# A change to a kernel

A Trainium2 kernel in raw Bass. Each change is traced through the code before it is run; then its result is given, and at the end why.

## The inputs

From the reference program:

~~~python
D_MODEL = 1024
BATCH = 1
SEQ = 512
DEPTH = 2
DEC_BATCH = 8
DEC_SEQ = 8
PAST_LEN = 256
PAGE_SIZE = 128
D_MIX = D_MODEL
D_A = D_MIX // 2
H_A = 8
DH_A = D_A // H_A
CHUNK = 128
D_B = D_MIX - D_A
H_B = 4
DV = D_B // H_B
DK = DV // 2
D_QK = H_B * 2 * DK
D_IN = 2 * D_A + 2 * D_QK + D_B
Q_BLOCK = 128
ATTN_SCALE = DK ** -0.5
NEG_INF = -1e30
N_GROUPS = 4
E_PER = 4
N_EXP = N_GROUPS * E_PER
TOP_K = 2
D_E = 256
EPS = 1e-6
kernel_name = "hymba_chunkmlp_diffattn_hmoe_step"
_drawn_inputs = setup_inputs
def setup_inputs(seed: int = 0) -> dict:
    key = jax.random.key(seed)
    ks = jax.random.split(key, 26)
    n_pages = PAST_LEN // PAGE_SIZE
    n_used = DEC_BATCH * n_pages
    n_pool = n_used + n_used // 4
    f = jnp.float32
    nrm = lambda k, shape, s: jax.random.normal(k, shape, f) * s
    gain = lambda k, shape: 1.0 + 0.02 * jax.random.normal(k, shape, f)
    page_table = jax.random.permutation(ks[4], n_pool)[:n_used].reshape(DEC_BATCH, n_pages).astype(jnp.int32)
    return {
        "x_prompt": nrm(ks[0], (BATCH, SEQ, D_MODEL), 1.0),
        "x_sample": nrm(ks[1], (DEC_BATCH, DEC_SEQ, D_MODEL), 1.0),
        "cache_k": nrm(ks[2], (DEPTH, n_pool, PAGE_SIZE, H_B, 2 * DK), 1.0),
        "cache_v": nrm(ks[3], (DEPTH, n_pool, PAGE_SIZE, H_B, DV), 1.0),
        "page_table": page_table,
        "norm1_g": gain(ks[5], (DEPTH, D_MODEL)),
        "w_in": nrm(ks[6], (DEPTH, D_MODEL, D_IN), D_MODEL ** -0.5),
        "a_vnorm_g": gain(ks[7], (DEPTH, D_A)),
        "a_ws": nrm(ks[8], (DEPTH, H_A, CHUNK, CHUNK), CHUNK ** -0.5),
        "a_bs": 1.0 + nrm(ks[9], (DEPTH, H_A, CHUNK), 0.02),
        "qn_g": gain(ks[10], (DEPTH, DK)),
        "kn_g": gain(ks[11], (DEPTH, DK)),
        "lam_q1": nrm(ks[12], (DEPTH, DK), 0.1),
        "lam_k1": nrm(ks[13], (DEPTH, DK), 0.1),
        "lam_q2": nrm(ks[14], (DEPTH, DK), 0.1),
        "lam_k2": nrm(ks[15], (DEPTH, DK), 0.1),
        "b_onorm_g": gain(ks[16], (DEPTH, DV)),
        "w_out": nrm(ks[17], (DEPTH, D_MIX, D_MODEL), D_MIX ** -0.5),
        "norm2_g": gain(ks[18], (DEPTH, D_MODEL)),
        "router_g": nrm(ks[19], (DEPTH, D_MODEL, N_GROUPS), D_MODEL ** -0.5),
        "router_e": nrm(ks[20], (DEPTH, D_MODEL, N_EXP), D_MODEL ** -0.5),
        "w_gate": nrm(ks[21], (DEPTH, N_EXP, D_MODEL, D_E), D_MODEL ** -0.5),
        "w_up": nrm(ks[22], (DEPTH, N_EXP, D_MODEL, D_E), D_MODEL ** -0.5),
        "w_down": nrm(ks[23], (DEPTH, N_EXP, D_E, D_MODEL), D_E ** -0.5),
    }
def setup_inputs(seed=0):
    import zlib
    import numpy as np
    out = dict(_drawn_inputs(seed))
    spreads = {}
    factors = {'a_vnorm_g': 8.108, 'a_bs': 9.624, 'b_onorm_g': 2.966, 'norm2_g': 4.162}
    for name, (base, spread) in spreads.items():
        noise = np.random.default_rng([zlib.crc32(name.encode()), seed]).standard_normal(out[name].shape)
        drawn = base * np.exp(spread * noise) if base else spread * noise
        out[name] = __import__('jax').numpy.asarray(drawn.astype(out[name].dtype))
    for name, factor in factors.items():
        out[name] = (out[name] * factor).astype(out[name].dtype)
    return out
~~~

## The kernel

This version passes the check below. Parts that the changes do not touch are left out, as marked.

~~~python
import math
from contextlib import ExitStack, contextmanager
import numpy as np
import concourse.bass as bass
from concourse import mybir
ALU = mybir.AluOpType
ACT = mybir.ActivationFunctionType
AX = mybir.AxisListType
F32 = mybir.dt.float32
BF16 = mybir.dt.bfloat16
P = 128
L = 2
D = 1024
KD = D // P
NT = 5
TP = 4
TOK = NT * P
NB, NS = 8, 8
NROW = NB * NS
H = 4
# ... lines 21 to 24 left out
E, G, EG = 16, 4, 4
# ... lines 26 to 29 left out
W = 512
HALF = KD // 2
PIECE = HALF * W
RING = 6
# ... lines 34 to 38 left out
EXTRA = 2 * (TP * P + NROW) // P - 1
# ... lines 40 to 50 left out
NPAR = _at
C_ID, C_CAUSAL, C_BATCH, C_SPREAD, C_FIRST = (slice(i * P, (i + 1) * P) for i in range(5))
NC32 = 8 * P + NT * 4 + 24
C_TRI = slice(5 * P, 7 * P)
C_IOTA = slice(7 * P, 8 * P)
C_ROWS = slice(8 * P, 8 * P + NT * 4)
# ... lines 57 to 59 left out
B_SWAP, B_SWAP_CAUSAL = slice(2 * P, 3 * P), slice(3 * P, 4 * P)
PAIRS = NB // 2
B_SAMPLE = slice(4 * P, 4 * P + PAIRS * NROW)
B_ONES, B_BEFORE, B_FOLD = (slice(4 * P + PAIRS * NROW + i * P, 4 * P + PAIRS * NROW + (i + 1) * P) for i in range(3))
NC16 = 7 * P + PAIRS * NROW
# ... lines 65 to 70 stand in the diff
        self.answers, self.begin = answers, start
        Count.every.append(self)
    def step(self, loop):
        if self.answers:
            return self.answers.step(loop)
# ... lines 76 to 82 stand in the diff
        out = local
        for n in names:
            if self.step(n):
# ... lines 86 to 97 stand in the diff
    after = {c: c.local for c in Count.every}
    with eng.Else():
        for c in before:
# ... lines 101 to 114 stand in the diff
    def others():
        with turns(eng, "extra") as q:
            only_if(eng, n_extra > q * 2 + 2, lambda: pair("x", q * 2 + 2, q), **moved)
# ... lines 118 to 124 stand in the diff
    with eng.Fori(0, TURNS[name]) as i:
        Count.loops.append((name, i, TURNS[name]))
        yield i
        Count.loops.pop()
    for c in Count.every:
        if c in before and c.local != before[c]:
# ... lines 131 to 137 stand in the diff
        def count(name, start=0, answers=None):
            return Count(ctx.enter_context(nc.semaphore(name)), name, totals, start, answers)
        h_rows = nc.dram_tensor("h_rows", [TOK, D], F32).ap()
        y_rows = nc.dram_tensor("y_rows", [2 * TOK, D], F32).ap()
        x = sb("x", [P, NT, D])
        ring = sb("ring", [P, RING, PIECE])
        hT_cols = sb("hT", [P, KD * TOK])
# ... lines 145 to 149 left out
        cat_cols = sb("cat", [P, KD * TOK])
# ... lines 151 to 157 left out
        qk = sb("qk", [P, 2 * H * TOK])
        qT, kT = (qk[:, i * H * TOK:(i + 1) * H * TOK].rearrange("p (h t) -> p h t", h=H) for i in range(2))
        hn2 = qk[:, :].rearrange("p (t n) -> p t n", t=NT)
        par = sb("par", [P, NPAR])
# ... lines 162 to 167 stand in the diff
        oS = sb("oS", [P, W])
        fold = sb("fold", [P, 64])
        c32 = sb("c32", [P, NC32])
        c16 = sb("c16", [P, NC16], BF16)
        st = sb("st", [P, 640])
        lg = sb("lg", [P, NT, 20])
        cmpA = cat_cols[:, 0:NT * NR * EG].rearrange("p (n j) -> p n j", j=EG)
        cmpB = cat_cols[:, 512:512 + NT * NR * EG].rearrange("p (n j) -> p n j", j=EG)
        sil = cat_cols[:, 1024:1536].rearrange("p (b f) -> p b f", b=2)
        act_sb = cat_cols[:, 1536:2048].rearrange("p (b f) -> p b f", b=2)
        actT = cat_cols[:, 2048:2560].rearrange("p (b f t) -> p b f t", b=2, f=2)
# ... lines 179 to 185 stand in the diff
        M = sb("M", [P, NT * E], BF16)
        placed = cat_cols[:, 3840:4240].rearrange("p (i n) -> p i n", i=5)
        gates = cat_cols[:, 4240:4320].rearrange("p (t e) -> p t e", t=NT)
        igat = sb("igat", [P, E + EXTRA + 2], mybir.dt.uint32)
        isca = sb("isca", [P, E + EXTRA], mybir.dt.uint32)
        icur = sb("icur", [P, 2, 2], mybir.dt.uint32)
        flags = sb("flags", [P, 16], mybir.dt.int32)
        half = sb("half", [P, 64])
        pages = sb("pages", [1, NB * PAGES], mybir.dt.int32)
        ps = ctx.enter_context(nc.psum_tensor("ps", [P, 8, 512], F32))
        stat = {}
# ... lines 197 to 206 left out
        full = {u: count(f"full_{u}") for u in FIRST}
        read = {u: count(f"read_{u}", 1, full[u]) for u in FIRST}
        def bank(u, k=0):
            return ps[:, FIRST[u] + k, :]
        landed = [count(f"landed_{s}") for s in range(RING)]
        piece_used = count("piece_used", CREDIT)
        x_in = [count(f"x_in{t}") for t in range(NT)]
        c32_in, c16_in = count("c32_in"), count("c16_in")
        par_in, ws_in = count("par_in"), count("ws_in")
        kc_in, vc_in = ([count(f"{n}_in{b}") for b in range(2)] for n in ("kc", "vc"))
        kc_used, vc_used = count("kc_used", 2), count("vc_used", 2)
        pages_in = count("pages_in")
        k_stored, va_stored, v_stored, stored = count("k_stored"), count("va_stored"), count("v_stored"), count("stored")
        act_s, dve_s, pool_s = count("act_s"), count("dve_s"), count("pool_s")
        dve_c, pool_c = count("dve_c"), count("pool_c")
        pool_passed = ctx.enter_context(nc.semaphore("pool_passed"))
        x_ready = count("x_ready", NT)
        h_stored = count("h_stored")
        hs_in = [count(f"hs_in{b}") for b in range(2)]
        hs_used = [count(f"hs_used{b}", 1) for b in range(2)]
# ... lines 227 to 233 stand in the diff
        GROUPS += [range(E + 4 * i, E + 4 * i + 4) for i in range(EXTRA // 4)]
        EXTRA_AT = {"e": W_LAYER, "x": W_LAYER + 2 * PER_EXPERT}
        INDEX_AT = {0: 2, 1: 3, 2: 4, 5: 5, 7: 6}
        UP_AT = [N_DENSE + max(3 * n - 1, 0) for n in range(E)]
# ... lines 238 to 257 left out
        def extra_slots(eng, name):
            eng.wait_ge(*dve_s.at("flags"))
            eng.sem_inc(passed[name], 1)
            return eng.value_load(flags[0:1, 0:1], min_val=0, max_val=EXTRA)
        @block.sync
# ... lines 263 to 279 stand in the diff
                    sp.dma_start(ring[:, SLOT[i], :], d["w"][bass.DynSlice(l * W_LAYER + PIECE_AT[i], 1), :, :].rearrange("a p n -> (a p) n")
                                 ).then_inc(*landed[SLOT[i]].inc("w", i, by=16))
                n_extra = extra_slots(sp, "sp")
                def load(key, b, number, q):
                    e = sp.value_load(flags[0:1, bass.DynSlice(number + 1, 1)] if key == "x" else flags[0:1, number + 1:number + 2], min_val=0, max_val=E - 1)
                    for j in range(PER_EXPERT):
                        i = EXTRA_AT[key] + b * PER_EXPERT + j
                        sp.wait_ge(piece_used.sem, l * PER_LAYER + q * (2 * PER_EXPERT) + (i - RING + 1 + CREDIT))
                        sp.dma_start(ring[:, SLOT[i], :],
                                     d["w"][bass.DynSlice(l * W_LAYER + e * PER_EXPERT + (N_DENSE + j), 1), :, :].rearrange("a p n -> (a p) n")
                                     ).then_inc(*landed[SLOT[i]].inc("w", i, by=16))
                extras(sp, n_extra, load, arrivals=landed)
            for t in range(NT):
                n = NROW if t == TP else P
                sp.wait_ge(x_ready.sem, L * NT + t + 1)
                sp.dma_start(d["ys"] if t == TP else d["yp"][t * P:(t + 1) * P, :], x[0:n, t, :]).then_inc(*stored.inc(by=16))
            sp.wait_ge(stored.sem, stored.now())
            sp.wait_ge(*v_stored.at("v"))
            sp.wait_ge(*va_stored.at("va"))
            sp.wait_ge(*k_stored.at("k"))
        @block.gpsimd
        def _(pool):
            nc.gpsimd.memset(half[:, :], -0.5).then_inc(*pool_c.inc())
            pool.dma_start(pages[:, :], d["pages"]).then_inc(*pages_in.inc(by=16))
            def wait(sem, value):
# ... lines 305 to 312 stand in the diff
            def cache_load(b, l, buffer, table, arrived, used, view):
                wait(used.sem, l * NB + (b + 1))
                for g in range(PAGES):
                    page = pool.value_load(pages[0:1, b * PAGES + g:b * PAGES + g + 1], min_val=0, max_val=NPOOL - 1)
                    pool.dma_start(buffer(b % 2, g), view(d[table][bass.DynSlice(l * NPOOL + page, 1)])).then_inc(*arrived[b % 2].inc("kv", b, by=16))
            def keys_load(b, l):
# ... lines 319 to 333 stand in the diff
                for t in range(NT):
                    wait(*dve_s.at("ssk", t))
                    rsqrt(stat["rsk"][:, 8 * t:8 * t + 8], stat["ssk"][:, 8 * t:8 * t + 8], 8, DK, ("rsk", t))
                wait(*dve_s.at("k", NT - 1))
                pool.dma_start(d["kp"][bass.DynSlice(l, 1), :, :, :].rearrange("a t p n -> (a p) t n"), kva[:, 0:TP, :]).then_inc(*k_stored.inc(by=16))
                pool.dma_start(d["ks"][bass.DynSlice(l, 1), :, :].rearrange("a p n -> (a p) n"), kva[0:NROW, TP, :]).then_inc(*k_stored.inc("k", by=16))
                for t in (TP - 1, TP):
                    wait(*read[f"S{t % 2}"].at("z", "v", t))
                pool.dma_start(d["vp"][bass.DynSlice(l, 1), :, :, :].rearrange("a t p n -> (a p) t n"), v[:, 0:TP, :]).then_inc(*v_stored.inc(by=16))
                pool.dma_start(d["vs"][bass.DynSlice(l, 1), :, :].rearrange("a p n -> (a p) n"), v[0:NROW, TP, :]).then_inc(*v_stored.inc("v", by=16))
                for t in range(NT):
                    wait(*dve_s.at("ssq", t))
# ... lines 346 to 349 left out
                def gate_root(t):
                    wait(*act_s.at("ssa", t))
                    rsqrt(stat["rsa"][:, t:t + 1], stat["ssa"][:, t:t + 1], 1, W, ("rsa", t))
                def head_root(t):
                    wait(*dve_s.at("sso", t))
# ... lines 355 to 367 left out
                wait(*dve_s.at("va", NT - 1))
                pool.dma_start(d["cvs"][bass.DynSlice(l, 1), :, :].rearrange("a p n -> (a p) n"), kva[0:NROW, TP, :]).then_inc(*va_stored.inc("va", by=16))
# ... lines 370 to 372 left out
                for t in range(NT):
                    wait(*act_s.at("ss2", t))
                    rsqrt(stat["rs"][:, t:t + 1], stat["ss"][:, t:t + 1], 1, D, ("rs2", t))
                def gather(b, index, key, landed):
                    if key[0] in "ex":
                        wait(*hs_used[b].at("tr", *key))
                    else:
                        wait(*hs_used[b].at("tr", *(key if key[0] == "m" else ("m", E - 2 + b)), less=int(key[0] == "m")))
                    pool.indirect_dma_start(hs[:, b, :], None, h_rows, bass.IndirectOffsetOnAxis(index, 0),
                                            bounds_check=TOK - 1, oob_is_err=False).then_inc(*landed.inc("hs", *key, by=16))
                def scatter(b, index, key, landed):
                    wait(*read["O"].at("down", *key))
                    pool.indirect_dma_start(y_rows, bass.IndirectOffsetOnAxis(index, 0), y_sb[:, b, :], None,
                                            bounds_check=2 * TOK - 1, oob_is_err=False).then_inc(*landed.inc("y", *key, by=16))
                wait(*h_stored.at("h", NT - 1))
                def gather_main(m):
                    wait(*dve_s.at("idx", min(g for g, es in enumerate(GROUPS) if m in es)))
                    gather(m % 2, igat[:, m:m + 1], ("m", m), hs_in[m % 2])
                for m in range(3):
                    gather_main(m)
                for n in range(E):
                    if n + 3 < E:
                        gather_main(n + 3)
                    if n == E - 2:
                        wait(*dve_s.at("flags"))
                        wait(*dve_s.at("idx", len(GROUPS) - 1))
                        n_extra = pool.value_load(flags[0:1, 0:1], min_val=0, max_val=EXTRA)
                    if n >= E - 2:
                        def first_extra():
                            gather(b, igat[:, E + b:E + b + 1], ("x0", b), hs_inx[b])
# ... lines 403 to 408 stand in the diff
                            return table[:, number + E + more:number + E + more + 1]
                        nc.gpsimd.tensor_copy(icur[:, b, c:c + 1], table[:, bass.DynSlice(number + (E + more), 1)]).then_inc(*pool_c.inc())
                        wait(pool_c.sem, pool_c.now())
                        return icur[:, b, c:c + 1]
                    def next_in():
                        gather(b, rows_at(igat, 2, 0), (key, b), hs_inx[b])
                    wait(*read["O"].at("down", key, b))
                    scatter(b, rows_at(isca, 0, 1), (key, b), y_outx[b])
                    only_if(pool, n_extra > number + 2, next_in, uncounted=hs_inx)
                extras(pool, n_extra, move, uncounted=[*hs_inx, *y_outx])
        ATT = [(i, h) for i in range(TP) for h in range(H)]
        @block.tensor
        def _(pe):
            pending = []
            def mm(out, lhsT, rhs, start=True, stop=True, inc=None, tr=False, loose=False):
                if tr:
                    ins = pe.transpose(out, lhsT, rhs)
                else:
                    ins = pe.matmul(out, lhsT, rhs, start=start, stop=stop, skip_group_check=loose)
                if inc:
                    ins.then_inc(*inc)
                elif pending:
                    c, label = pending.pop(0)
                    ins.then_inc(*c.inc(*label))
            def claim(u):
                pe.wait_ge(read[u].sem, full[u].now(1))
            def turn_rows(stage, t, ready):
                rows = hn2[:, t, :] if stage == "h2" else hn[:, t % 2, :]
                pe.wait_ge(*ready)
                for hf in range(2):
                    u = f"T{hf}"
                    claim(u)
                    for j in range(HALF):
                        k = hf * HALF + j
                        mm(bank(u)[:, j * P:(j + 1) * P], rows[:, k * P:(k + 1) * P], ident, tr=True,
                           inc=full[u].inc(stage, t, hf) if j == HALF - 1 else None)
# ... lines 445 to 452 stand in the diff
                    for t in range(NT):
                        u = f"S{t % 2}"
                        if c > 0:
                            claim(u)
                        else:
# ... lines 458 to 460 left out
                            for hf in range(2):
                                pe.wait_ge(*read[f"T{hf}"].at("h1", t, hf))
# ... lines 463 to 686 left out
                def down(b, key, i):
# ... lines 688 to 717 left out
                n_extra = extra_slots(pe, "pe")
                def slot(key, b, number, q):
                    i = EXTRA_AT[key] + b * PER_EXPERT
                    pe.reg_add(gathered[b], gathered[b], 16)
                    turn_in(b, (key, b), (hs_inx[b].sem, pe.snap(gathered[b])))
# ... lines 723 to 729 left out
        def _(act):
            def store_rows(t):
                act.wait_ge(*dve_s.at("hn2", t))
                act.dma_start(h_rows[t * P:(t + 1) * P, :], hn2[:, t, :]).then_inc(*h_stored.inc("h", t, by=16))
            scratch = {"ss1": o_sb[:, :, :].rearrange("p a n -> p (a n)"), "ss2": sqj[:, :, :].rearrange("p a n -> p (a n)")}
# ... lines 735 to 744 stand in the diff
                    act.wait_ge(x_ready.sem, l * NT + (t + 1))
                    square("ss1", t)
                for t in range(3):
                    square_first(t)
                def evacuate(name, dst):
                    for t in range(NT):
                        u = f"S{t % 2}"
                        act.wait_ge(*full[u].at("z", name, t))
                        if name in "kq":
# ... lines 754 to 757 left out
                            nc.scalar.activation(sqj[:, t % 2, :], bank(u), ACT.Square).then_inc(*act_s.inc("sq", name, t))
# ... lines 759 to 794 left out
                def probs(n):
# ... lines 796 to 799 left out
                    for m in range(2):
                        c = 2 * (n % 4) + m
                        ins = nc.scalar.activation(e_sb[:, n % 2, m, 0:(i + 1) * P], bank(f"S{n % 2}", m)[:, 0:(i + 1) * P], ACT.Exp,
# ... lines 803 to 814 left out
                def sample_turned(g, u):
                    act.wait_ge(*full[u].at("pT", g))
                    for c in range(2):
                        ins = nc.scalar.copy(aTs[:, c, :, :, c * NS:(c + 1) * NS],
# ... lines 819 to 847 left out
                nc.scalar.activation(lg[:, :, :], lg[:, :, :], ACT.Exp).then_inc(*act_s.inc("lgexp"))
                def silu(b, key):
                    act.wait_ge(*full[f"S{b}"].at("gu", *key))
                    nc.scalar.activation(sil[:, b, :], bank(f"S{b}")[:, 0:DE], ACT.Silu).then_inc(*act_s.inc("sil", *key))
                def act_turned(b, key):
                    act.wait_ge(*full["J"].at("actT", *key))
                    nc.scalar.copy(actT[:, b, :, :], bank("J")[:, 0:2 * P].rearrange("p (f t) -> p f t", f=2)).then_inc(*read["J"].inc("actT", *key))
                def result(b, key, reused):
                    act.wait_ge(*full["O"].at("down", *key))
                    if reused:
                        act.wait_ge(*y_out[b].at("y", "m", E - 2 + b if key[0] in "ex" else key[1] - 2))
                    nc.scalar.copy(y_sb[:, b, :], ps[:, 6:8, :].rearrange("p a n -> p (a n)")).then_inc(*read["O"].inc("down", *key))
# ... lines 860 to 866 left out
                n_extra = extra_slots(act, "act")
                def slot(key, b, number, q):
                    silu(b, (key, b))
                    act_turned(b, (key, b))
                    result(b, (key, b), True)
# ... lines 872 to 888 stand in the diff
            def link(ins):
# ... lines 890 to 901 stand in the diff
                        dve.wait_ge(x_in[t].sem, 16)
                    dve.wait_ge(*pool_c.at(stage_r, t))
                    vec.tensor_scalar(hn2[:, t, :] if stage == "h2" else hn[:, t % 2, :], x[:, t, :], stat["rs"][:, t:t + 1], None, ALU.mult).then_inc(*dve_s.inc("hn" + stage[1], t))
                def turned(t):
                    for hf in range(2):
                        dve.wait_ge(*full[f"T{hf}"].at(stage, t, hf))
                        g = par[:, PAR[gain]][:, hf * HALF:(hf + 1) * HALF].unsqueeze(2).to_broadcast([P, HALF, P])
                        vec.tensor_tensor(hT[:, hf * HALF:(hf + 1) * HALF, t * P:(t + 1) * P],
                                          bank(f"T{hf}").rearrange("p (j t) -> p j t", j=HALF), g, ALU.mult).then_inc(*read[f"T{hf}"].inc(stage, t, hf))
                return scaled, turned
            def norm_rows(stage, stage_r, gain):
                scaled, turned = norm_tile(stage, stage_r, gain)
                for t in range(NT + 1):
                    if t < NT:
                        scaled(t)
                    if t >= 1:
                        turned(t - 1)
            def groups(ap, n, w):
                return ap.rearrange("p (n w) -> p n w", n=n)
            def wide(ap, n, w):
# ... lines 922 to 930 stand in the diff
                for i in range(2):
                    link(vec.tensor_tensor(tmp[:, i * DK:(i + 1) * DK], lam[:, 2 * i * DK:(2 * i + 1) * DK], lam[:, (2 * i + 1) * DK:(2 * i + 2) * DK], ALU.mult))
                vec.tensor_reduce(stat["lam"][:, 0:2], groups(tmp[:, 0:2 * DK], 2, DK), AX.X, ALU.add).then_inc(*dve_s.inc("lamdot"))
                link(vec.memset(hn[:, :, :], 0.0))
                def sums(name, t):
                    dve.wait_ge(*act_s.at("sq", name, t))
                    if name == "q":
                        dve.wait_ge(dve_c.sem, dve_c.now())
                    vec.tensor_reduce(stat["ssk"][:, 8 * t:8 * t + 8], groups(sqj[:, t % 2, :], 8, DK), AX.X, ALU.add).then_inc(*dve_s.inc("ss" + name, t))
                for t in range(NT):
                    sums("k", t)
                for t in range(NT):
                    dve.wait_ge(*pool_c.at("rsk", t))
# ... lines 944 to 946 left out
                    vec.tensor_tensor(z, z, across(par[:, PAR["kn"]], 8, DK), ALU.mult).then_inc(*dve_s.inc("k", t))
                for t in range(NT):
                    sums("q", t)
                for t in range(NT):
                    dve.wait_ge(*pool_c.at("rsq", t))
# ... lines 952 to 957 left out
                def sample_queries():
                    for m in range(2):
                        for c in range(2):
                            r, at = slice(m * DK, (m + 1) * DK), 2 * NS * c + NS * m
                            ins = vec.tensor_copy(qS[r, :, :, at:at + NS].rearrange("p (g c) h t -> p c g h t", c=2)[:, c],
                                                  qT[r, :, TP * P:TP * P + NROW].rearrange("p h (g c t) -> p c g h t", c=2, t=NS)[:, c])
                    ins.then_inc(*dve_s.inc("qS"))
# ... lines 965 to 1017 left out
                        vec.tensor_tensor(groups(o, H, DV), groups(bank("O"), H, DV), wide(stat["r0"][:, 4 * (t % 2):4 * (t % 2) + 4], H, DV), ALU.mult
                                          ).then_inc(*read["O"].inc("o", t))
# ... lines 1020 to 1039 left out
                    vec.tensor_scalar(out, src, par[:, PAR["on"]], par[:, PAR["keep"]], ALU.mult, ALU.mult).then_inc(*read[u].inc("oT", t))
# ... lines 1041 to 1050 left out
                def add_out(n, t):
                    u = f"S{n}"
                    dve.wait_ge(*full[u].at("y", n, t))
                    cols = x[:, t, n * W:(n + 1) * W]
# ... lines 1055 to 1083 left out
                scaled, turned = norm_tile("h2", "rs2", "g2")
# ... lines 1085 to 1095 left out
                dve.wait_ge(*full["O"].at("logits"))
                vec.tensor_copy(lg[:, :, :], bank("O")[:, 0:NT * 20].rearrange("p (t n) -> p t n", t=NT)).then_inc(*read["O"].inc("logits"))
                dve.wait_ge(*read["O"].at("logits"))
# ... lines 1099 to 1102 left out
                cols = lg[:, :, :].rearrange("p t (s j) -> p (t s) j", j=EG)
# ... lines 1104 to 1107 left out
                first = c32[:, C_FIRST][:, 0:EG * EG].rearrange("p (j i) -> p j i", j=EG).unsqueeze(1).to_broadcast([P, sets, EG, EG])
                link(vec.tensor_tensor(B4, B4, first, ALU.mult))
                link(vec.tensor_tensor(A, A, B, ALU.add))
                link(vec.tensor_reduce(stat["rank"], A, AX.X, ALU.add))
                ranks = stat["rank"].rearrange("p (t s j) -> p t s j", t=NT, j=EG)
                link(vec.tensor_scalar(stat["goh"].rearrange("p (t g) -> p t g", t=NT), ranks[:, :, 0, :], 0.5, None, ALU.is_lt))
                ex = stat["ex"].rearrange("p (n j) -> p n j", j=EG)
# ... lines 1115 to 1125 stand in the diff
                vec.scalar_tensor_tensor(R, bank("I")[:, 0:NT * E], 1.0, M[:, :], ALU.add, ALU.mult).then_inc(*read["I"].inc("ranks"))
                dve.wait_ge(*read["I"].at("ranks"))
                iota = c32[:, C_IOTA]
                def one_hot(s, places, label=None):
                    ins = vec.tensor_tensor(onehot[:, s % 4, :, :], places.unsqueeze(2).to_broadcast([P, NT, P]), across(iota, NT, P), ALU.is_equal)
                    if label is not None:
                        ins.then_inc(*dve_s.inc("onehot", label))
                    return ins
                def index(g):
                    dve.wait_ge(*full["I"].at("idx", g))
                    n = len(GROUPS[g])
                    cols = bank("I")[:, 0:4 * n].rearrange("p (s c) -> p s c", c=4)
                    s0 = GROUPS[g][0]
                    link(vec.tensor_reduce(work[:, 0:n], cols[:, :, 0:3], AX.X, ALU.add))
                    vec.scalar_tensor_tensor(work[:, 4:4 + n], cols[:, :, 3], float(TOK), work[:, 0:n], ALU.mult, ALU.add).then_inc(*read["I"].inc("idx", g))
                    dve.wait_ge(*read["I"].at("idx", g))
                    vec.tensor_scalar(igat[:, s0:s0 + n], work[:, 0:n], SKIP, None, ALU.add)
                    vec.tensor_scalar(isca[:, s0:s0 + n], work[:, 4:4 + n], SKIP, None, ALU.add).then_inc(*dve_s.inc("idx", g))
# ... lines 1144 to 1162 left out
                def logits_down():
                    link(vec.tensor_copy(stat["ex"].rearrange("p (t n) -> p t n", t=NT), lg[:, :, G:NR]))
                    link(vec.tensor_reduce(stat["gm"], lgg, AX.X, ALU.max))
                    link(vec.tensor_tensor(lgg, lgg, wide(stat["gm"], NT, G), ALU.subtract))
                    link(vec.tensor_reduce(stat["em"], ex, AX.X, ALU.max))
                    link(vec.tensor_tensor(ex, ex, wide(stat["em"], NT * G, EG), ALU.subtract))
# ... lines 1169 to 1174 stand in the diff
                    link(vec.tensor_tensor(stat["ex"], stat["ex"], M[:, :], ALU.mult))
                    link(vec.tensor_reduce(stat["es"], ex, AX.X, ALU.add))
                    link(vec.scalar_tensor_tensor(stat["es"], stat["goh"], -1.0, stat["es"], ALU.mult, ALU.add))
                    link(vec.tensor_scalar(stat["es"], stat["es"], 1.0, 1e-30, ALU.add, ALU.max))
                    link(vec.reciprocal(stat["em"], stat["es"]))
# ... lines 1180 to 1185 left out
                        link(vec.tensor_reduce(stat["gAB"][:, a * NT:(a + 1) * NT], work.rearrange("p (t e) -> p t e", t=NT), AX.X, ALU.add))
                def extra_plan():
# ... lines 1188 to 1206 left out
                    vec.tensor_copy(flags[:, 1:1 + EXTRA], work[:, 0:EXTRA]).then_inc(*dve_s.inc("flags"))
# ... lines 1208 to 1218 left out
                def gated(b, key):
                    dve.wait_ge(*act_s.at("sil", *key))
# ... lines 1221 to 1234 left out
                        in_turned((n + 1) % 2, ("m", n + 1))
                    gated(n % 2, ("m", n))
                n_extra = extra_slots(dve, "dve")
                def slot(key, b, number, q):
# ... lines 1239 to 1254 stand in the diff
def layout(a):
    f = np.float32
    def blocks(w):
        k, n = w.shape
# ... lines 1259 to 1261 left out
    for l in range(L):
        parts = w[l * W_LAYER:(l + 1) * W_LAYER]
        cols = blocks(w_in[l])
# ... lines 1265 to 1271 left out
    par = np.zeros((L, P, NPAR), f)
# ... lines 1273 to 1278 left out
    for l in range(L):
        init = 0.8 - 0.6 * math.exp(-0.3 * l)
# ... lines 1281 to 1289 left out
    c32 = np.zeros((P, NC32), f)
# ... lines 1291 to 1300 left out
    rows = np.zeros((P, NT, 4))
# ... lines 1302 to 1307 left out
    c16 = np.zeros((P, NC16), f)
# ... lines 1309 to 1315 left out
    row, key = np.arange(32), np.arange(64)
# ... lines 1317 to 1330 left out
    for n, shape in _SHAPES:
# ... lines 1332 to 1338 left out
    for _ in range(2):
# ... lines 1340 to 1346 left out
~~~

## The check

Each version is built for the chip and then run in the instruction-level simulator with its race detector on. The run must end, and the outputs must be finite and agree with the reference within bounds. A version can fail by a data race, a semaphore race, a deadlock, NaN or inf, wrong values, a read of memory that it has not written, or a refusal by the build. The simulator fills memory that was never written with NaN and refuses most reads of bytes that still belong to an earlier tile. The race detector takes semaphore waits and drains, with what follows from them, as order. Queue order serves between TensorE's matmuls and transposes, except in the row-tile case below; on another engine it does not order a compute instruction's write after an earlier compute instruction's read, whatever the distance. It also counts as data races, when nothing orders them, two engines on one PSUM bank and 32-partition quadrant, reads included; two matmuls from different row tiles of one tiling mode into one bank and quadrant; and two Pool instructions in which different Q7 cores both read or both write the same 16 partitions, the cores being counted from each operand's start partition. A wait on an engine's compute instruction covers its earlier compute instructions. Most reads of SBUF or PSUM bytes last written under another tensor's name are refused, padding included.

## Change 1, to the kernel above

~~~diff
--- before.py
+++ after.py
@@ -65,6 +65,7 @@
 class Count:
     loops = []
     every = []
+    layer = 0
     def __init__(self, sem, name, totals, start=0, answers=None):
         self.sem, self.name, self.totals = sem, name, totals
         self.local, self.where = start, totals.setdefault(("where", name), {})
@@ -76,7 +77,7 @@
         return self.totals.get((self.name, loop), 0)
     def inc(self, *label, by=1):
         self.local += by
-        self.where[label] = (self.local, tuple(n for n, _, _ in Count.loops))
+        self.where[(Count.layer, *label)] = (self.local, tuple(n for n, _, _ in Count.loops))
         return self.sem, by
     def value(self, local, names):
         active = {n: i for n, i, _ in Count.loops}
@@ -86,12 +87,16 @@
                 out = (active[n] if n in active else TURNS[n] - 1) * self.step(n) + out
         return out
     def at(self, *label, less=0):
-        local, names = (self.answers or self).where.get(label, (1 + less, ()))
+        local, names = (self.answers or self).where.get((Count.layer, *label), (1 + less, ()))
         return self.sem, self.value(local - less + (self.begin if self.answers else 0), names)
     def now(self, more=0):
         return self.value(self.local + more, [n for n, _, _ in Count.loops])
-TURNS = {"layer": L, "extra": EXTRA // 2 - 1}
-def only_if(eng, cond, body, arrivals=(), uncounted=()):
+TURNS = {"extra": EXTRA // 2 - 1}
+def layers():
+    for l in range(L):
+        Count.layer = l
+        yield l
+def only_if(eng, cond, body, arrivals=(), uncounted=(), otherwise=None):
     before = {c: c.local for c in Count.every}
     with eng.If(cond):
         body()
@@ -101,14 +106,16 @@
             c.local = before[c]
         if not arrivals:
             eng.drain()
+        if otherwise:
+            otherwise()
         for c in before:
-            if after[c] != before[c] and c not in uncounted:
+            if after[c] != c.local and c not in uncounted:
                 if c in arrivals:
                     eng.wait_ge(c.sem, c.now())
-                eng.sem_inc(c.sem, after[c] - before[c])
+                eng.sem_inc(c.sem, after[c] - c.local)
                 c.local = after[c]
     eng.nop()
-def extras(eng, n_extra, slot, **moved):
+def extras(eng, n_extra, slot, done=None, otherwise=None, **moved):
     def pair(key, number, q):
         slot(key, 0, number, q)
         only_if(eng, n_extra > number + 1, lambda: slot(key, 1, number + 1, q), **moved)
@@ -118,7 +125,9 @@
     def first():
         pair("e", 0, 0)
         only_if(eng, n_extra > 2, others, **moved)
-    only_if(eng, n_extra > 0, first, **moved)
+        if done:
+            done()
+    only_if(eng, n_extra > 0, first, otherwise=otherwise, **moved)
 @contextmanager
 def turns(eng, name):
     before = {c: c.local for c in Count.every}
@@ -131,7 +140,7 @@
             c.totals[(c.name, name)] = c.local - before[c]
             c.local = before[c] + TURNS[name] * (c.local - before[c])
 def program(nc, totals, d):
-    Count.loops, Count.every = [], []
+    Count.loops, Count.every, Count.layer = [], [], 0
     with ExitStack() as ctx:
         def sb(name, shape, dt=F32):
             return ctx.enter_context(nc.sbuf_tensor(name, shape, dt))
@@ -162,6 +171,7 @@
         ws = sb("ws", [P, HA, P])
         kc = sb("kc", [P, 2, H, PAGES * P])
         vc = sb("vc", [P, 2, PAGES, W])
+        blank = vc[:, 0, :, :].rearrange("p g n -> p (g n)")
         sqj = sb("sqj", [P, 2, W])
         tmp = sb("tmp", [P, W])
         o_sb = sb("o_sb", [P, 2, W])
@@ -179,7 +189,7 @@
         onehot = cat_cols[:, 2560:3840].bitcast(BF16).rearrange("p (b t s) -> p b t s", b=4, t=NT)
         hs = hT_cols[:, 0:2 * D].rearrange("p (b n) -> p b n", b=2)
         hsT = hT_cols[:, 2 * D:4 * D].rearrange("p (b k t) -> p b k t", b=2, k=KD)
-        both = [cols[:, b * 2 * D:(b + 1) * 2 * D].rearrange("p (a n) -> p a n", a=2) for cols in (hT_cols, qk) for b in range(2)]
+        y_low, y_high = (cols[:, :].rearrange("p (t n) -> p t n", t=NT) for cols in (qk, cat_cols))
         y_sb = hn
         rows_of = sb("rows_of", [P, NT, E, 4], BF16)
         rows_ofx = sb("rows_ofx", [P, EXTRA, NT, 4], BF16)
@@ -227,7 +237,8 @@
         y_out = [count(f"y_out{b}") for b in range(2)]
         hs_inx = [count(f"hs_inx{b}") for b in range(2)]
         y_outx = [count(f"y_outx{b}") for b in range(2)]
-        y_in = [count(f"y_in{b}") for b in range(4)]
+        early_in, low_in, high_in = ([count(f"{n}_in{t}") for t in range(NT)] for n in ("early", "low", "high"))
+        id_in, blank_out = count("id_in"), count("blank_out")
         passed = {e: ctx.enter_context(nc.semaphore(f"passed_{e}")) for e in ("sp", "act", "dve", "pe")}
         block = ctx.enter_context(nc.Block())
         GROUPS = [range(0, 2), range(2, 4), range(4, 8), range(8, 12), range(12, 16)]
@@ -263,17 +274,23 @@
         def _(sp):
             for c in [*read.values(), piece_used, kc_used, vc_used, x_ready, *hs_used]:
                 sp.sem_inc(c.sem, c.begin)
-            for t in range(NT):
+            def x_load(t):
                 n = NROW if t == TP else P
                 sp.dma_start(x[0:n, t, :], d["xs"] if t == TP else d["xp"][t * P:(t + 1) * P, :]).then_inc(*x_in[t].inc(by=16))
-                if t == 0:
-                    sp.dma_start(c32[:, :], d["c32"]).then_inc(*c32_in.inc(by=16))
-                    sp.dma_start(cat_cols[:, 0:NC16], d["c16"]).then_inc(*c16_in.inc(by=16))
-            with turns(sp, "layer") as l:
+            x_load(0)
+            sp.dma_start(c32[:, C_ID], d["c32"][:, C_ID]).then_inc(*id_in.inc(by=16))
+            for l in layers():
                 for i in range(W_LAYER):
                     sp.wait_ge(piece_used.sem, l * PER_LAYER + (before_it(i) + 1 + CREDIT))
-                    if i == 0:
-                        sp.wait_ge(x_ready.sem, l * NT + 2)
+                    if i == 2 and l == 0:
+                        for t in range(1, NT):
+                            x_load(t)
+                        sp.dma_start(c32[:, P:NC32], d["c32"][:, P:NC32]).then_inc(*c32_in.inc(by=16))
+                        sp.dma_start(cat_cols[:, 0:NC16], d["c16"]).then_inc(*c16_in.inc(by=16))
+                    elif i == 2:
+                        Count.layer = l - 1
+                        sp.wait_ge(*high_in[TP].at("high"))
+                        Count.layer = l
                     if i == N_DENSE:
                         sp.wait_ge(*full["O"].at("o", TP - 1))
                         sp.wait_ge(*full[SO_AT[3]].at("so", 3))
@@ -305,8 +322,7 @@
                 pool.wait_ge(sem, value)
                 pool.sem_inc(pool_passed, 1)
             def rsqrt(dst, src, n, size, label):
-                if Count.loops:
-                    wait(pool_c.sem, pool_c.now())
+                wait(pool_c.sem, pool_c.now())
                 nc.gpsimd.tensor_scalar(stat["ms"][:, 0:n], src, 1.0 / size, EPS, ALU.mult, ALU.add).then_inc(*pool_c.inc())
                 wait(pool_c.sem, pool_c.now())
                 nc.gpsimd.tensor_tensor(dst, stat["ms"][:, 0:n], half[:, 0:n], ALU.pow).then_inc(*pool_c.inc(*label))
@@ -319,15 +335,23 @@
                 cache_load(b, l, lambda c, g: kc[:, c, :, g * P:(g + 1) * P], "ck", kc_in, kc_used, lambda a: a.rearrange("a p h t -> (a p) h t"))
             def values_load(b, l):
                 cache_load(b, l, lambda c, g: vc[:, c, g, :], "cv", vc_in, vc_used, lambda a: a.rearrange("a p n -> (a p) n"))
-            with turns(pool, "layer") as l:
-                wait(read["J"].sem, l * full["J"].step("layer") + 1)
+            for l in layers():
+                if l:
+                    Count.layer = l - 1
+                    wait(*read["J"].at("actT", "x", 1))
+                    Count.layer = l
                 pool.dma_start(par[:, :], d["par"][bass.DynSlice(l, 1), :, :].rearrange("a p n -> (a p) n")).then_inc(*par_in.inc("par", by=16))
                 for t in range(NT):
                     wait(*act_s.at("ss1", t))
                     rsqrt(stat["rs"][:, t:t + 1], stat["ss"][:, t:t + 1], 1, D, ("rs1", t))
                     if t == 2:
                         pool.dma_start(ws[:, :, :], d["ws"][bass.DynSlice(l, 1), :, :, :].rearrange("a p h t -> (a p) h t")).then_inc(*ws_in.inc("ws", by=16))
-                wait(pages_in.sem, 16)
+                if l == 0:
+                    wait(*dve_s.at("blank"))
+                    for t in range(NT):
+                        pool.dma_start(y_rows[t * P:(t + 1) * P, :], blank).then_inc(*blank_out.inc(by=16))
+                    wait(pages_in.sem, 16)
+                    wait(blank_out.sem, blank_out.now())
                 for b in range(2):
                     keys_load(b, l)
                     values_load(b, l)
@@ -403,6 +427,12 @@
                         b = n - (E - 2)
                         only_if(pool, n_extra > b, first_extra, uncounted=hs_inx)
                     scatter(n % 2, isca[:, n:n + 1], ("m", n), y_out[n % 2])
+                    if n == E - 2:
+                        for b in range(2):
+                            wait(*y_out[b].at("y", "m", E - 2 - b))
+                        for t in range(NT):
+                            pool.dma_start(y_low[0:NROW if t == TP else P, t, :], y_rows[t * P:t * P + (NROW if t == TP else P), :]
+                                           ).then_inc(*early_in[t].inc("early", by=16))
                 def move(key, b, number, q):
                     def rows_at(table, more, c):
                         if key == "e":
@@ -445,8 +475,8 @@
             gathered = [pe.alloc_register(f"gathered{b}") for b in range(2)]
             for reg in gathered:
                 pe.reg_mov(reg, 0)
-            pe.wait_ge(c32_in.sem, 16)
-            with turns(pe, "layer"):
+            pe.wait_ge(id_in.sem, 16)
+            for l in layers():
                 def arrived(i):
                     pe.wait_ge(*landed[SLOT[i]].at("w", i))
                 def rows(name, c):
@@ -735,10 +765,12 @@
             scattered = [act.alloc_register(f"scattered{b}") for b in range(2)]
             for reg in scattered:
                 act.reg_mov(reg, 0)
-            with turns(act, "layer") as l:
+            act.wait_ge(pool_c.sem, 1)
+            for l in layers():
+                nc.scalar.activation(scratch["ss1"][:, 0:1], half[:, 0:1], ACT.Square).then_inc(*act_s.inc("table"))
                 def square(stage, t):
-                    if t:
-                        act.wait_ge(*act_s.at(stage, t - 1))
+                    if t or stage == "ss1":
+                        act.wait_ge(act_s.sem, act_s.now())
                     nc.scalar.activation(scratch[stage], x[:, t, :], ACT.Square, accum_out=stat["ss"][:, t:t + 1]).then_inc(*act_s.inc(stage, t))
                 def square_first(t):
                     act.wait_ge(x_in[t].sem, 16)
@@ -872,17 +904,27 @@
                     act.reg_add(scattered[b], scattered[b], 16)
                     act.wait_ge(y_outx[b].sem, act.snap(scattered[b]))
                     act.sem_inc(passed["act"], 1)
-                extras(act, n_extra, slot)
-                for t in range(NT):
+                def high_load(t):
                     n = NROW if t == TP else P
-                    if t == 0:
-                        act.wait_ge(*full["O"].at("down", "x", 1))
-                        for b in range(2):
-                            act.wait_ge(*y_out[b].at("y", "m", E - 2 + b))
-                    if t == TP:
-                        act.wait_ge(x_ready.sem, l * NT + (NT + t - 3))
-                    for a in range(2):
-                        act.dma_start(both[t % 4][0:n, a, :], y_rows[a * TOK + t * P:a * TOK + t * P + n, :]).then_inc(*y_in[t % 4].inc("y", t, by=16))
+                    act.dma_start(y_high[0:n, t, :], y_rows[TOK + t * P:TOK + t * P + n, :]).then_inc(*high_in[t].inc("high", by=16))
+                def scattered_mains():
+                    for b in range(2):
+                        act.wait_ge(*y_out[b].at("y", "m", E - 2 + b))
+                    act.wait_ge(*full["O"].at("down", "x", 1))
+                def load_again():
+                    scattered_mains()
+                    for t in range(NT + 2):
+                        if t < NT:
+                            n = NROW if t == TP else P
+                            act.wait_ge(*early_in[t].at("early"))
+                            act.dma_start(y_low[0:n, t, :], y_rows[t * P:t * P + n, :]).then_inc(*low_in[t].inc("low", by=16))
+                        if t >= 2:
+                            high_load(t - 2)
+                def load_high():
+                    scattered_mains()
+                    for t in range(NT):
+                        high_load(t)
+                extras(act, n_extra, slot, done=load_again, otherwise=load_high)
         @block.vector
         def _(dve):
             vec = nc.vector
@@ -890,12 +932,14 @@
                 ins.then_inc(*dve_c.inc())
                 dve.wait_ge(dve_c.sem, dve_c.now())
             vec.memset(x[NROW:P, TP, :], 0.0)
-            dve.wait_ge(c32_in.sem, 16)
-            dve.wait_ge(c16_in.sem, 16)
-            vec.tensor_copy(c16[:, :], cat_cols[:, 0:NC16]).then_inc(*dve_s.inc("init"))
-            rows = c32[:, C_ROWS].rearrange("p (t c) -> p t c", c=4)
-            vec.tensor_copy(rows_of[:, :, :, :], rows.unsqueeze(2).to_broadcast([P, NT, E, 4]))
-            vec.tensor_copy(rows_ofx[:, :, :, :], rows.unsqueeze(1).to_broadcast([P, EXTRA, NT, 4]))
+            vec.memset(blank, 0.0).then_inc(*dve_s.inc("blank"))
+            def constants():
+                dve.wait_ge(c32_in.sem, 16)
+                dve.wait_ge(c16_in.sem, 16)
+                vec.tensor_copy(c16[:, :], cat_cols[:, 0:NC16]).then_inc(*dve_s.inc("init"))
+                rows = c32[:, C_ROWS].rearrange("p (t c) -> p t c", c=4)
+                vec.tensor_copy(rows_of[:, :, :, :], rows.unsqueeze(2).to_broadcast([P, NT, E, 4]))
+                vec.tensor_copy(rows_ofx[:, :, :, :], rows.unsqueeze(1).to_broadcast([P, EXTRA, NT, 4]))
             def norm_tile(stage, stage_r, gain):
                 def scaled(t):
                     if stage == "h1":
@@ -922,9 +966,11 @@
                 return ap.unsqueeze(2).to_broadcast([P, n, w])
             def across(ap, n, w):
                 return ap.unsqueeze(1).to_broadcast([P, n, w])
-            with turns(dve, "layer"):
-                dve.wait_ge(*par_in.at("par"))
-                norm_rows("h1", "rs1", "g1")
+            for l in layers():
+                if l == 0:
+                    dve.wait_ge(*par_in.at("par"))
+                    norm_rows("h1", "rs1", "g1")
+                    constants()
                 dve.wait_ge(*ws_in.at("ws"))
                 vec.tensor_tensor(ws[:, :, :], ws[:, :, :], across(c32[:, C_CAUSAL], HA, P), ALU.mult).then_inc(*dve_s.inc("ws"))
                 lam = par[:, PAR["lam"]]
@@ -1115,11 +1161,16 @@
                 flat = placed[:, :, :]
                 selA, selB, R, win, work = (flat[:, i, :] for i in range(5))
                 goh4 = wide(stat["goh"], NT * G, EG)
-                for sel, op, c in ((selA, ALU.is_lt, 0.5), (selB, ALU.is_equal, 1.0)):
-                    link(vec.scalar_tensor_tensor(sel.rearrange("p (t g j) -> p t g j", t=NT, j=EG), ranks[:, :, 1:1 + G, :], c,
-                                                  goh4.rearrange("p (t g) j -> p t g j", t=NT), op, ALU.mult))
-                link(vec.memset(placed[NROW:P, 0:2, TP * E:NT * E], 0.0))
-                vec.tensor_tensor(M[:, :], selA, selB, ALU.add).then_inc(*dve_s.inc("M"))
+                link(vec.scalar_tensor_tensor(selA.rearrange("p (t g j) -> p t g j", t=NT, j=EG), ranks[:, :, 1:1 + G, :], 1.5,
+                                              goh4.rearrange("p (t g) j -> p t g j", t=NT), ALU.is_lt, ALU.mult))
+                link(vec.memset(placed[NROW:P, 0, TP * E:NT * E], 0.0))
+                vec.tensor_copy(M[:, :], selA).then_inc(*dve_s.inc("M"))
+                one, other = groups(selA, NT * G, EG), groups(win, NT * G, EG)
+                vec.memset(other[:, :, 0:1], 0.0)
+                vec.tensor_copy(other[:, :, 1:2], one[:, :, 0:1])
+                link(vec.tensor_tensor(other[:, :, 2:3], one[:, :, 0:1], one[:, :, 1:2], ALU.add))
+                link(vec.tensor_tensor(other[:, :, 3:4], other[:, :, 2:3], one[:, :, 2:3], ALU.add))
+                link(vec.tensor_tensor(selB, selA, win, ALU.mult))
                 vec.tensor_copy(rows_of[:, :, :, 3], selB.rearrange("p (t e) -> p t e", t=NT))
                 dve.wait_ge(*full["I"].at("ranks"))
                 vec.tensor_copy(stat["cnt"], bank("I")[:, NT * E:(NT + 1) * E])
@@ -1169,6 +1220,7 @@
                     vec.tensor_copy(lg[:, :, G:20], stat["ex"].rearrange("p (t n) -> p t n", t=NT)).then_inc(*dve_s.inc("lgsub"))
                 def gate_values():
                     dve.wait_ge(*act_s.at("lgexp"))
+                    link(vec.tensor_tensor(selA, selA, selB, ALU.subtract))
                     link(vec.tensor_reduce(stat["gs"], lgg, AX.X, ALU.add))
                     link(vec.reciprocal(stat["gw"], stat["gs"]))
                     link(vec.tensor_copy(stat["ex"].rearrange("p (t n) -> p t n", t=NT), lg[:, :, G:20]))
@@ -1239,16 +1291,30 @@
                     in_turned(b, (key, b))
                     gated(b, (key, b))
                 extras(dve, n_extra, slot)
-                for t in range(NT):
+                def add_rows(t, a, rows, arrival):
                     n = NROW if t == TP else P
-                    dve.wait_ge(*y_in[t % 4].at("y", t))
-                    for a in range(2):
-                        ins = vec.scalar_tensor_tensor(x[0:n, t, :], both[t % 4][0:n, a, :], stat["gAB"][0:n, a * NT + t:a * NT + t + 1],
-                                                       x[0:n, t, :], ALU.mult, ALU.add)
-                        if a:
-                            ins.then_inc(*x_ready.inc())
-                        else:
-                            link(ins)
+                    dve.wait_ge(*arrival)
+                    return vec.scalar_tensor_tensor(x[0:n, t, :], rows[0:n, t, :], stat["gAB"][0:n, a * NT + t:a * NT + t + 1], x[0:n, t, :], ALU.mult, ALU.add)
+                def add_low(t):
+                    dve.wait_ge(*early_in[t].at("early"))
+                    link(add_rows(t, 0, y_low, low_in[t].at("low")))
+                def add_high(t):
+                    add_rows(t, 1, y_high, high_in[t].at("high")).then_inc(*x_ready.inc())
+                scaled, turned = norm_tile("h1", "rs1", "g1")
+                for t in range(NT + 4):
+                    if t < NT:
+                        add_low(t)
+                    if 2 <= t < NT + 2:
+                        add_high(t - 2)
+                    if l + 1 < L:
+                        Count.layer = l + 1
+                        if 3 <= t < NT + 3:
+                            scaled(t - 3)
+                        if t == 4:
+                            dve.wait_ge(*par_in.at("par"))
+                        if t >= 4:
+                            turned(t - 4)
+                        Count.layer = l
         return totals
 _SHAPES = [("yp", (4 * P, D)), ("ys", (NROW, D)), ("kp", (L, TP, P, W)), ("vp", (L, TP, P, W)), ("ks", (L, NROW, W)),
            ("vs", (L, NROW, W)), ("cvs", (L, NROW, W))]
~~~

### Trace

1. Hunks in order.
 - `Count`: labels are keyed by `Count.layer`. The "layer" loop is unrolled by `layers()`.
 - `only_if`/`extras`: gain `otherwise` and `done`.
 - Views: `blank` (in `vc`), `y_low` (all of `qk`), `y_high` (all of `cat_cols`). `both` goes.
 - Semaphores: `y_in` is replaced by `early_in`, `low_in`, `high_in`, `id_in`, `blank_out`.
 - sync: loads x tile 0 and the identity first, the rest at piece 2; layer 1 waits on `high_in[TP]`.
 - gpsimd: zeroes 640 rows of `y_rows`, and issues early low loads at n = 14.
 - tensor: waits on `id_in`.
 - scalar: runs a Square on `half`, and loads high and low rows.
 - vector: moves the constants, orders choices by index, and folds the next layer's h1 norm into the tail.

2. Do labels set outside the loop get the right layer? `Count.layer` is 1 when one engine's body ends. If the bodies are traced in order, `dve_s.inc("blank")` is stored as (1,"blank"). Pool looks up (0,"blank"), misses, and gets the default `(1 + less, ())`, which is 1. The blank memset is the first `dve_s` increment, so 1 is its value. Sync's closing `v_stored.at("v")` is evaluated with layer 1, the layer meant. Sync's switch to `l - 1` reaches (0,"high"), and pool's reaches (0,"actT","x",1).

3. Counts without the layer loop: `local` runs on through both layers. `x_ready` starts at 5, so layer 1's first square waits for 6 and the final stores wait for 11 to 15; five increments per layer give 15. EXTRA = 8 and TURNS["extra"] = 3 are unchanged. Whether unrolled `value_load`s exhaust registers cannot be decided from the printed lines.

4. `only_if` in the Else: `c.local = before[c]`, then `load_high` adds 16 to each `high_in`. After it `after[c] == c.local` for those, so none is paid twice. `low_in` was not touched, so it receives `sem_inc` 16. `load_high` waits on `full["O"]` "down","x",1 before scalar pays its own debts; PE pays `full["O"]` in its own Else after a drain and needs none of scalar's payments there. No cycle arises.

5. Start. `half` is covered by `act.wait_ge(pool_c.sem, 1)`, and the following square waits `act_s.now()`. PE transposes with `ident`; its definition is left out, but the load of `C_ID` with `id_in` fits it. DVE's own use of the other constants follows `constants()`. PE's later use of them is in omitted lines. Could scalar write `cat_cols` before the c16 copy? Evacuating k reuses `sqj[:, t % 2, :]`, which DVE's `sums`, after `constants()`, reads; the wait itself is unseen. Sync loads c16 after piece 2's wait, which needs nothing from DVE's constants.

6. `blank` is 2 × 512 = 1024 columns, one row of D. Five DMAs of 128 rows make 640 = TOK, the lower half of `y_rows`. Pool waits `blank_out` at 80 before `values_load` rewrites `vc`. So early loads never read unwritten rows, even where an overflow expert holds the low choice.

7. Choice order: `selA` first holds both chosen experts (rank < 1.5). `win` holds for j = 0..3: 0, s0, s0+s1, s0+s1+s2. `selB = selA * win` marks the second by index. The third sum is linked before the fourth, and the fourth before the product; those links cover the memset and copy too. M keeps the union, and `selA - selB` follows in `gate_values`. Padding rows are zeroed in plane 0 and so are zero in plane 1. Expert 15 has j = 3: if chosen, one earlier member is chosen as well, so it always writes the upper half.

8. Early load at n = 14: `y_out[0]` is awaited for m = 14 and `y_out[1]` for m = 13, which cover earlier mains of each parity, since `result` waits m − 2. Only expert 15 remains, and by step 7 it touches rows from 640 up. Is `qk` free? `hn2` was read by the h stores, which pool awaited, and by transposes before the mains; the wait on y 14 goes through PE's down 14.

9. With n_extra > 0, does an overflow scatter meet the early read? `scatter` waits only `read["O"]`; no printed line makes it wait for `early_in`. A low row held by an overflow expert would be read early and written without order between them. The stale value is harmless, since `load_again` waits `early_in`, then reloads after `y_outx`; as an access pair it stays unordered. The Trainium skill's DMA page says that nothing orders DMAs across the 16 engines, so queue order cannot close this for these copies. It needs an expert over its 128 slots. 576 tokens with two choices over 16 experts average 72, with a spread near 8 for independent routing. Overflow looks unlikely with these drawn weights, though a shared component in the residual stream could tilt the routing.

10. `y_high` over `cat_cols`: sil, act_sb, actT, onehot and placed live there. `scattered_mains` awaits `full["O"]` for the last down, which follows the DVE's last `gated` and scalar's `actT` copy. High rows are all written: every real token has a second choice, and tile 4 loads only 64 rows. In layer 1 `cat` writes come after `x_ready` has passed through act, pool and DVE.

11. The tail: t = 0 add_low 0; t = 2 add_high 0; t = 3 scaled 0; t = 4 scaled 1, par wait, turned 0; t = 8 turned 4. `scaled(0)` writes `hn`, which is also `y_sb`: add_high waited on `high_in`, issued after the `y_out` waits and any `y_outx` waits. `scaled(2)` at t = 5 follows turned 0, so PE has read buffer 0. The order of scaled and turned equals `norm_rows`, and adds wait only on loads, or scalar's `sem_inc` of `low_in`, that need nothing from this tail, so no cycle enters. `turned` writes `hT` over hs and hsT after waiting for PE's layer 1 transposes, which cover its earlier reads. Scaled's read of x after add_high passes through x_ready, act and pool.

12. Semaphores: 17 new against 4 removed, with `low_in` fed by either branch but never both. Pool's layer 1 `par` load waits for scalar's last actT copy, past all layer 0 gains.

13. Weighing: no certain fault stands. The riskiest access is the early read of `y_rows` beside later scatters; expert 15's is closed by `selB = selA * win`, and an overflow's only by no expert exceeding 128. Register use and the omitted constant waits remain smaller doubts. A pass is forecast, with a data race as the main alternative.

Verdict before the run: it passes the check (chance of passing: 71 in 100).

### Result

The version failed with a data race.

~~~text
RaceCondition: Single-core race (core 0)
WRITE(y_rows) without proper synchronization with prior op READ(y_rows) that updates early_in3 to 16, but this WRITE only waited on early_in3 >= 0. Both are SDMA packets (numbered per (queue, engine) ring, over the whole run, in the order their producers registered them): prior is packets on SWDGE queue 0 (qPoolDynamic) engines 0,1,2,3,4,5,6,7,8,9,10,11,12,13,14,15 (#80 on engine 0); current is packet #84 on SWDGE queue 0 (qPoolDynamic) engine 0: one is a single packet on engine 0 and the other is sprayed over several engines, of which that one is not known to move, alone, the bytes both touch [cut]
Prior Instruction I-1853 :  PL DMACopy out=[dt.float32@qk_set+3072:[[5120, 128], [1, 1024]]] in=[dt.float32@y_rows_set+393216:[[1024, 128], [1, 1024]]] queue=qPoolDynamic mode=Copy oob_is_err=True cce_op=AluOpType.bypass single_packet=False ant_dge_precooked=False  update:S[early_in3]+=16
Current Instruction I-1879 :  PL DMACopy out=[dt.float32@y_rows_set:[[1024, 1280], [1, 1024]]] in=[dt.float32@hn_set:[[2048, 128], [1, 1024]], dt.uint32@isca_set+16:[[24, 128], [1, 1]], R[Pool_val_1279_1877]] queue=qPoolDynamic mode=Copy oob_is_err=False cce_op=AluOpType.bypass single_packet=False ant_dge_precooked=False  update:S[y_outx0]+=16
~~~

## Trying a fix

Step 9 found this: I-1853 is the early load of tile 3 (early_in3 to 16), and I-1879, updating y_outx0, is the first overflow scatter. It waited on early_in3 >= 0 only. A wait in `move` before that scatter also covers the other four tiles and later slots.

~~~diff
--- before.py
+++ after.py
@@ -435,4 +435,7 @@
                                            ).then_inc(*early_in[t].inc("early", by=16))
                 def move(key, b, number, q):
+                    if key == "e" and b == 0:
+                        for t in range(NT):
+                            wait(*early_in[t].at("early"))
                     def rows_at(table, more, c):
                         if key == "e":
~~~

Pool now holds full counts of all five early loads before any overflow scatter, and `extras` always enters through slot "e", 0. The loads are already issued and need nothing from the waiting branch, so no deadlock follows; no count inside the branch changes. Expert 15's scatter stays in the upper half. The remaining risk is a later fault hidden by this one, in `load_again`, the tail's reuse of `hn`, layer 1 or left-out lines. Chance of passing: 77 in 100.

The patched version passed the check.

The run confirms that the wait closes the race and that no other fault this check can see hid behind it; the patched version was not run on a chip. It cures the fault, giving up the overlap of the early loads with the first overflow scatter; just before pool's `extras` would also do, at the price of waiting without overflow. "no count inside the branch changes" holds for `Count` objects; `wait` adds five to `pool_passed`.

## Why change 1 failed

The rule is on the Trainium skill's DMA page: nothing orders DMAs across the 16 engines, and the ordering an author has is the completion semaphore. Within one ring a later write does follow an earlier read, but here one is a single packet on engine 0 and the other is spread over several engines, of which that one is not known to move, alone, the bytes both touch.

Before the change all loads from `y_rows` stood in scalar's tail, behind the waits on `y_out` and the overflow slots' waits on `y_outx`.

By the code a chip would not get wrong data. When the branch runs, `load_again` waits `early_in` and rereads every low row after the `y_outx` waits, and `add_low` waits `low_in`. The early bytes are discarded and the scatter is a plain write.

The trace in hindsight. Step 9 found the exact pair and said rightly that nothing printed orders it. It then discounted the finding on odds: 1152 choices over 16 experts is 72, "a spread near 8 for independent routing". The run refutes the guess that overflow was unlikely: I-1879 stands in the branch that needs `n_extra > 0`, and it ran. Independence was never checked. All tokens pass through shared weights, and the input code scales `a_bs` (base 1.0) by 9.624; the step only brushed past a shared component as a tilt. The kernel also carries EXTRA = 8 overflow slots, and the change itself adds `load_again` for that branch. An unordered pair on a branch with so much machinery should have led the forecast.

Step 13 repeats the error by resting on "no expert exceeding 128". Its other claim, that `selB = selA * win` keeps expert 15 out of rows below 640, fits both runs: the patched version adds no wait before that scatter and passed.

To carry over. When a change reads a DRAM buffer early while a conditional branch may still scatter into it, look for a wait on the read's completion semaphore, direct or through another engine, before that scatter. A later reload saves the values but not the order, and an average load does not show that the branch stays untaken.
